# A change to a kernel

A Trainium2 kernel in Tile. Each change is traced through the code before it is run; then its result is given, and at the end why.

## The inputs

From the reference program:

~~~python
D_MODEL = 1024
BATCH = 1
SEQ = 512
DEPTH = 2
N_MIXERS = 2
EXPAND = 2
D_INNER = EXPAND * D_MODEL
M_HEADS = 4
M_HEAD_DIM = D_INNER // M_HEADS
CONV_WIDTH = 4
G_HEADS = 4
G_KEY_DIM = D_INNER // 2
G_KEY_HEAD = G_KEY_DIM // G_HEADS
G_VAL_HEAD = D_INNER // G_HEADS
G_GATE_RANK = 16
G_GATE_TAU = 16.0
G_IN_WIDTH = 2 * G_KEY_DIM + 2 * D_INNER + G_GATE_RANK
CHUNK = 64
NORM_EPS = 1e-6
N_MLSTM_LAYERS = (DEPTH + 1) // 2
N_GLA_LAYERS = DEPTH // 2
kernel_name = 'hybrid_mlstm_gla_sandwich'
_drawn_inputs = setup_inputs
def setup_inputs(seed: int = 0) -> dict:
    key = jax.random.key(seed)
    ks = jax.random.split(key, 24)
    nA, nB, E, D = N_MLSTM_LAYERS, N_GLA_LAYERS, D_INNER, D_MODEL
    def nrm(k, shape, scale=1.0):
        return jax.random.normal(k, shape, jnp.float32) * scale
    f_bias = jnp.linspace(3.0, 6.0, M_HEADS, dtype=jnp.float32)[None, :] + nrm(ks[10], (nA, M_HEADS), 0.1)
    i_bias = nrm(ks[11], (nA, M_HEADS), 0.1)
    return {
        'x': nrm(ks[0], (BATCH, SEQ, D)),
        'pre_norm_w': 1.0 + nrm(ks[1], (DEPTH, D), 0.02),
        'post_norm_w': 1.0 + nrm(ks[2], (DEPTH, D), 0.02),
        'm_w_in': nrm(ks[3], (nA, D, 2 * E), D ** -0.5),
        'm_conv_w': nrm(ks[4], (nA, CONV_WIDTH, E), CONV_WIDTH ** -0.5),
        'm_conv_b': nrm(ks[5], (nA, E), 0.02),
        'm_wq': nrm(ks[6], (nA, M_HEADS, M_HEAD_DIM, M_HEAD_DIM), M_HEAD_DIM ** -0.5),
        'm_wk': nrm(ks[7], (nA, M_HEADS, M_HEAD_DIM, M_HEAD_DIM), M_HEAD_DIM ** -0.5),
        'm_wv': nrm(ks[8], (nA, M_HEADS, M_HEAD_DIM, M_HEAD_DIM), M_HEAD_DIM ** -0.5),
        'm_w_gate': nrm(ks[9], (nA, 3 * E, 2 * M_HEADS), 0.1 * (3 * E) ** -0.5),
        'm_b_gate': jnp.concatenate([i_bias, f_bias], axis=-1),
        'm_norm_w': 1.0 + nrm(ks[12], (nA, E), 0.02),
        'm_skip': 1.0 + nrm(ks[13], (nA, E), 0.02),
        'm_w_out': nrm(ks[14], (nA, E, D), E ** -0.5),
        'g_w_in': nrm(ks[15], (nB, D, G_IN_WIDTH), D ** -0.5),
        'g_w_gate_up': nrm(ks[16], (nB, G_GATE_RANK, G_KEY_DIM), G_GATE_RANK ** -0.5),
        'g_b_gate': nrm(ks[17], (nB, G_KEY_DIM), 0.1),
        'g_norm_w': 1.0 + nrm(ks[18], (nB, E), 0.02),
        'g_w_out': nrm(ks[19], (nB, E, D), E ** -0.5),
    }
def setup_inputs(seed=0):
    import zlib
    import numpy as np
    out = dict(_drawn_inputs(seed))
    spreads = {}
    factors = {}
    for name, (base, spread) in spreads.items():
        noise = np.random.default_rng([zlib.crc32(name.encode()), seed]).standard_normal(out[name].shape)
        drawn = base * np.exp(spread * noise) if base else spread * noise
        out[name] = __import__('jax').numpy.asarray(drawn.astype(out[name].dtype))
    for name, factor in factors.items():
        out[name] = (out[name] * factor).astype(out[name].dtype)
    return out
~~~

## The kernel

This version passes the check below. Parts that the changes do not touch are left out, as marked.

~~~python
from contextlib import ExitStack
import numpy as np
import concourse.bass as bass
import concourse.tile as tile
from concourse import mybir
from concourse._compat import with_exitstack
F32 = mybir.dt.float32
F32R = mybir.dt.float32r
I32 = mybir.dt.int32
AF = mybir.ActivationFunctionType
ALU = mybir.AluOpType
AX = mybir.AxisListType
P = 128
T = 512
D = 1024
E = 2048
KD = D // P
KE = E // P
NH = 4
HT = 4
EPS = 1e-6
NEG = -1.0e30
OFF = [0, 512, 896, 1152]
WID = [512, 384, 256, 128]
SW = 1280
PV_PRE = 0
PV_POST = 16
PV_CW = 32
PV_CB = 96
PV_MNW = 112
PV_SKIP = 128
PV_GB = 144
PV_GNW = 152
PV_BI = 168
PV_BF = 169
NPV = 170
MAX_HALF = 32.0
NT2 = 59
LA = 3
FLA = 2
HLA = 6
NRAW = 3
def exact_scores(nc, A, G, qraw, kraw, sq, masks, tmps, pss, mm, lvl_masks):
    for i in range(2):
        nc.sync.dma_start(masks[i], lvl_masks[i])
    e, sc = tmps
    for h in range(NH):
        nc.vector.memset(A[h], 0.0)
        for lv, half in enumerate([256, 128, 64, 32, 16, 8, 4, 2, 1, 0]):
            for i in range(2):
                g, q, k = (z[2 * h + i] for z in (G, qraw, kraw))
                if half == 0:
                    nc.vector.tensor_copy(sq[i], q)
                    nc.vector.tensor_copy(sq[2 + i], k)
                    continue
                gb = g.rearrange("p (b t) -> p b t", t=2 * half)
                nc.vector.tensor_sub(e.rearrange("p (b t) -> p b t", t=2 * half), gb,
                                     gb[:, :, half - 1:half].broadcast_to(list(gb.shape)))
                nc.scalar.activation(e, e, AF.Abs)
                nc.scalar.activation(e, e, AF.Exp, scale=-1.0 / 16)
                nc.vector.tensor_mul(sq[i], q, e)
                nc.vector.tensor_mul(sq[2 + i], k, e)
            if half >= P:
                for sb in range(4):
                    s0 = sb * P
                    if s0 % (2 * half) >= half:
                        continue
                    t0 = s0 - s0 % (2 * half) + half
                    ps = pss[sb % 2]
                    for i in range(2):
                        mm(ps[:, 0:half], sq[2 + i][:, s0:s0 + P], sq[i][:, t0:t0 + half], i == 0, i == 1)
                    a0 = OFF[sb] + t0 - s0
                    nc.scalar.mul(A[h][:, a0:a0 + half], ps[:, 0:half], 1.0 / 16)
                continue
            m = masks[(lv - 2) // 4][:, (lv - 2) % 4 * P:((lv - 2) % 4 + 1) * P]
            for sb in range(4):
                ps = pss[sb % 2]
                sl = slice(sb * P, (sb + 1) * P)
                for i in range(2):
                    mm(ps[:, 0:P], sq[2 + i][:, sl], sq[i][:, sl], i == 0, i == 1)
                nc.scalar.mul(sc[:, sl], ps[:, 0:P], 1.0 / 16)
                nc.vector.copy_predicated(A[h][:, OFF[sb]:OFF[sb] + P], m, sc[:, sl])
@with_exitstack
def tile_mlstm_gla(ctx, tc, xT, pvec, cst, wg, wgv, w_min, w_qk, w_v, w_mout,
                   w_gqk, w_gr, w_gu, w_gv, w_gz, w_gout, pw, lvl_masks, out):
    nc = tc.nc
    cp = ctx.enter_context(tc.tile_pool(name="cp", bufs=1))
    wp = ctx.enter_context(tc.tile_pool(name="wp", bufs=3))
    tp = ctx.enter_context(tc.tile_pool(name="tp", bufs=1))
    dp = ctx.enter_context(tc.tile_pool(name="dp", bufs=1, space=bass.MemoryType.DRAM))
    pp = ctx.enter_context(tc.tile_pool(name="pp", bufs=1, space=bass.MemoryType.PSUM))
    ctx.enter_context(tc.manual_schedule(engines={mybir.EngineType.PE, mybir.EngineType.Activation,
                                                  mybir.EngineType.DVE}))
    def t2(name, dt=F32):
        return tp.tile([P, T], dt, tag="t2", bufs=NT2, name=name)
    def t2s(name, n, dt=F32):
        return [t2(f"{name}{i}", dt) for i in range(n)]
    def t5(name, dt=F32):
        return tp.tile([P, SW], dt, tag="t5", bufs=7, name=name)
    def psum(name):
        return pp.tile([P, T], F32, tag="ps", bufs=8, name=name)
    def mm(out, lhsT, rhs, start, stop, more=False):
        nc.tensor.matmul(out, lhsT=lhsT, rhs=rhs, start=start, stop=stop, skip_group_check=more)
    HALF = [slice(0, T // 2), slice(T // 2, T)]
    FULL = slice(0, T)
    table = [None]
    def use(name):
        if table[0] != name:
            nc.scalar.preload_act_table_set(name)
            table[0] = name
    LNEXP, SILU = "natural_log_exp_and_others", "silu_and_others"
    def split(hi, lo, src):
        nc.scalar.copy(hi, src)
        nc.vector.tensor_sub(lo, src, hi.bitcast(F32))
    jobs, laters, steps, spare = [], [], [], []
    def job(fn, *srcs, n=1, b=0, la=LA):
        jobs.append((fn, srcs, n, b, la))
    def later(k, fn):
        laters.append([k, fn])
    def load_raw(src):
        raw = wp.tile([P, 1024], F32, tag="raw", name="raw")
        nc.sync.dma_start(raw, src)
        return raw
    def split_chunk(raw, kind):
        if kind == "ring":
            hi = wp.tile([P, 1024], F32R, tag="whi", bufs=4, name="whi")
            lo = wp.tile([P, 1024], F32R, tag="wlo", bufs=4, name="wlo")
        elif kind == "keep":
            hi, lo = t5("khi", F32R)[:, 0:1024], t5("klo", F32R)[:, 0:1024]
        else:
            hi, lo = t2s("khi", 2, F32R), t2s("klo", 2, F32R)
            for i in range(2):
                split(hi[i], lo[i], raw[:, i * T:(i + 1) * T])
            return hi, lo
        split(hi, lo, raw)
        return [hi[:, 0:T], hi[:, T:]], [lo[:, 0:T], lo[:, T:]]
    def part(w, off, n):
        return w[off // T][:, off % T:off % T + n]
    def run_jobs():
        srcs = [x for j in jobs for x in j[1]]
        loads = [(i, x) for i, s in enumerate(srcs) for x in s["loads"]]
        got = [[] for _ in srcs]
        formed, ready = [], []
        n = dict(load=0, live=0)
        def load_some():
            while n["load"] < len(loads):
                i, (ap, home) = loads[n["load"]]
                if home is None and n["live"] == NRAW or home and i > len(ready) + HLA:
                    break
                if home is None:
                    got[i].append(load_raw(ap))
                    n["live"] += 1
                else:
                    got[i].append(home())
                    nc.sync.dma_start(got[i][-1], ap)
                n["load"] += 1
        def form_some():
            while len(formed) < min(len(ready) + 1 + FLA, len(srcs)):
                load_some()
                i = len(formed)
                s = srcs[i]
                if len(got[i]) < len(s["loads"]):
                    break
                formed.append(s["form"](*got[i]) if s["form"] else got[i][0])
                n["live"] -= s["free"][0]
        used = 0
        for fn, ss, steps_n, b, la in jobs:
            used += len(ss)
            while len(ready) < min(used + la, len(srcs)):
                form_some()
                i = len(ready)
                ready.append(split_chunk(formed[i], srcs[i]["kind"]))
                if srcs[i]["after"]:
                    srcs[i]["after"]()
                n["live"] -= srcs[i]["free"][1]
            due = [x for x in laters if x[0] <= 1]
            for x in laters:
                x[0] -= 1
            for x in due:
                laters.remove(x)
                x[1]()
            for _ in range(steps_n):
                if steps:
                    steps.pop(0)()
            for _ in range(b):
                if spare:
                    spare.pop(0)()
            fn(*ready[used - len(ss):used])
        assert not steps and not laters and not spare
        jobs.clear()
    def source(loads, kind="ring", form=None, after=None, free=(0, 1)):
        return dict(loads=loads, kind=kind, form=form, after=after, free=free)
    ring = lambda ap: source([(ap, None)])
    use(SILU)
    xt = t2s("x", KD)
    pv = cp.tile([P, NPV], F32, name="pv")
    nc.scalar.dma_start(pv, pvec)
    def col(i, rows=P):
        return pv[0:rows, i:i + 1]
    raw0 = [wp.tile([P, 1024], F32, tag="raw", name="raw") for _ in range(2)]
    cs = cp.tile([P, 4 * P + 20], F32, name="cs")
    def load_half(i, j):
        sl = slice(j * T, (j + 1) * T)
        nc.sync.dma_start(raw0[i][:, sl], w_min[i][:, sl])
    for k in range(KD):
        nc.sync.dma_start(xt[k], xT[k * P:(k + 1) * P])
        if k < 2:
            load_half(k, 0)
        elif k == 3:
            load_half(0, 1)
            load_half(1, 1)
    nc.sync.dma_start(cs, cst)
    ident = cs[:, 0:P]
    ones_f = cs[:, P:2 * P]
    selg = cs[:, 3 * P:4 * P]
    csr = cp.tile([P, 3 * P + 20], F32R, name="csr")
    ident_r = csr[:, 0:P]
    ones_r = csr[:, P:2 * P]
    mneg_r = csr[:, 2 * P:3 * P]
    sel_r = csr[:, 3 * P:3 * P + 20]
    epst = cp.tile([P, 1], F32, name="epst")
    nc.vector.memset(epst, EPS)
    tiny = cp.tile([P, 1], F32, name="tiny")
    nc.vector.memset(tiny, 1e-37)
    warm = t2("warm", F32R)
    nc.vector.memset(warm.bitcast(F32), 0.0)
    wps = psum("warm")
    for _ in range(9):
        mm(wps, warm[:, 0:P], warm, True, True)
    def rstd_of(accs, n, sl=FULL):
        ps = psum("ssq")[:, sl]
        for i, acc in enumerate(accs):
            mm(ps, ones_f, acc[:, sl], i == 0, i == len(accs) - 1)
        rs = t2("rs")
        use(LNEXP)
        nc.scalar.activation(rs[:, sl], ps, AF.Ln, bias=epst, scale=1.0 / n)
        nc.scalar.activation(rs[:, sl], rs[:, sl], AF.Exp, scale=-0.5)
        return rs
    def add_square(acc, src, sl=FULL, eng=nc.vector):
        sq = t2("sq")
        nc.scalar.square(sq[:, sl], src)
        if acc is None:
            return sq
        eng.tensor_add(acc[:, sl], acc[:, sl], sq[:, sl])
        return acc
    def proj(ps, chunk, rhi, rlo, start=True, stop=True, sl=FULL):
        whi, wlo = chunk
        n = len(rhi)
        for k in range(n):
            wh, wl = part(whi, k * P, P), part(wlo, k * P, P)
            mm(ps, wh, rhi[k][:, sl], start and k == 0, False)
            mm(ps, wh, rlo[k][:, sl], False, False)
            mm(ps, wl, rhi[k][:, sl], False, stop and k == n - 1)
    def natural(pss, chunk, base, lhi, llo, total):
        whi, wlo = chunk
        for kk in range(2):
            k = base + kk
            wh, wl = whi[kk], wlo[kk]
            for st in range(4):
                tb = slice(st * P, (st + 1) * P)
                mm(pss[st], lhi[k][:, tb], wh, k == 0, False)
                mm(pss[st], lhi[k][:, tb], wl, False, False)
                mm(pss[st], llo[k][:, tb], wh, False, k == total - 1)
# ... lines 264 to 266 left out
    def first_mm(i, k):
        (whi, wlo), ps = first[i], fps[i]
        wh, wl = part(whi, k * P, P), part(wlo, k * P, P)
        mm(ps, wh, ghi[k], k == 0, False)
        mm(ps, wh, glo[k], False, False)
        mm(ps, wl, ghi[k], False, k == KD - 1)
    def split_half(raw, hl, i):
        sl = slice(i * T, (i + 1) * T)
        split(hl[0][:, sl], hl[1][:, sl], raw[:, sl])
    wfirst = [[wp.tile([P, 1024], F32R, tag=t, bufs=4, name=t) for t in ("whi", "wlo")] for _ in range(2)]
# ... lines 277 to 296 left out
    uc_d = dp.tile([KE, P, T], F32, name="uc_d")
    gacc = psum("gacc")
    gcount = [0]
    def gate_add(w, hi, lo):
        for r in (hi, lo):
            mm(gacc[0:16, :], w, r, gcount[0] == 0, False)
            gcount[0] += 1
    vg = cp.tile([P, NH, 4, 8], F32, name="vg")
    vmean = cp.tile([P, 4 * NH], F32, name="vmean")
    def v_gate_load(h, g):
        if g < 2 and h == 0:
            st["wv5", g] = t5("wv")
        st["wv", h, g] = st["wv5", g // 2 % 2][:, g % 2 * T:(g % 2 + 1) * T]
        nc.sync.dma_start(st["wv", h, g], wgv[h, g:g + 1, :].broadcast_to([P, T]))
    def v_gate(h, g, i):
        j, w, o = t2("vp"), st["wv", h, g], vg[:, h, i, g:g + 1]
        if (g + i) % 2 and (h < NH - 1 or g < 4):
            nc.gpsimd.tensor_mul(j, V[h][i], w)
            later(2, lambda: nc.scalar.activation(j, j, AF.Copy, accum_out=o))
        else:
            nc.vector.scalar_tensor_tensor(j, V[h][i], 1.0, w, op0=ALU.mult, op1=ALU.mult, accum_out=o)
        if i == 3 and g + 4 < 8:
            v_gate_load(h, g + 4)
    def v_gates(h):
        for g in (0, 1, 2, 3):
            v_gate_load(h, g)
        spare.extend([lambda g=g, i=i: v_gate(h, g, i) for g in range(8) for i in range(4)])
    def v_gates_end():
        for h in range(1, NH):
            nc.vector.tensor_add(vg[:, 0], vg[:, 0], vg[:, h])
        for i in range(4):
            mm(gacc[0:8, i * P:(i + 1) * P], vg[:, 0, i, :], ident, False, i == 3)
    A = [None] * NH
    V = [None] * NH
    st = {}
    uh, ul, ch, cl, q, kq = ({} for _ in range(6))
    def u_split(n, src):
        uh[n], ul[n] = t2("uhi", F32R), t2("ulo", F32R)
        split(uh[n], ul[n], src)
# ... lines 336 to 341 left out
        def act():
            uc = t2("uc")
            use(SILU)
            nc.scalar.activation(uc, c, AF.Silu)
            ch[n], cl[n] = t2("chi", F32R), t2("clo", F32R)
            split(ch[n], cl[n], uc)
            us = t2("us")
            nc.scalar.mul(us, uc, col(PV_SKIP + n))
            nc.sync.dma_start(uc_d[n], us)
        later(1, act)
    def u_scaled(ns, pss):
        us = t2s("u32", len(ns))
        for u, ps in zip(us, pss):
            nc.vector.tensor_mul(u, ps, st["rsx"])
        for n, u in zip(ns, us):
            u_split(n, u)
        steps.extend([lambda n=n, u=u: u_conv(n, u) for n, u in zip(ns, us)])
    def h_step(ks):
        hs = t2s("hf", len(ks))
        for k, hf in zip(ks, hs):
            nc.vector.scalar_tensor_tensor(hf, xt[k], col(PV_PRE + k), st["rsx"], op0=ALU.mult, op1=ALU.mult)
        for k, hf in zip(ks, hs):
            split(hhi[k], hlo[k], hf)
# ... lines 365 to 386 left out
    def v_evac(h, pss):
        V[h] = t2s(f"V{h}", 4)
        for i in range(4):
            nc.scalar.activation(V[h][i], pss[i], AF.Copy, accum_out=vmean[:, 4 * h + i:4 * h + i + 1])
        c = vmean[:, 4 * h:4 * h + 4]
        nc.vector.tensor_scalar_mul(c, c, -1.0 / T)
        v_gates(h)
    def v_job(h, c):
        def run(chunk):
            if c == 0:
                st["v"] = [psum("v") for _ in range(4)]
            pss = st["v"]
            natural(pss, chunk, 2 * c, [uh[4 * h + i] for i in range(4)], [ul[4 * h + i] for i in range(4)], 4)
            if c == 1:
                later(1, lambda: v_evac(h, pss))
        job(run, ring(w_v[2 * h + c]), n=1, b=4)
# ... lines 403 to 416 left out
            def gates():
                for e in range(2):
                    n = 4 * h + 2 * c + e
                    gate_add(wgr[:, 16 * which + n, :], *d[n])
            later(2 if h else 3, gates)
        job(run, ring(w_qk[which, 2 * h + c]), n=1, b=(1, 4, 4, 6)[h])
    def score(h):
        A[h] = t5(f"A{h}")
        for sb in range(4):
            ps = psum("sc")
# ... lines 427 to 441 left out
        def run(chunk):
            ps = psum("z")
            proj(ps, chunk, *((ghi, glo) if early else (hhi, hlo)))
            def evac():
                zs[i] = t2(f"z{i}")
                if early:
                    nc.vector.tensor_mul(zs[i], ps, st["rsx"])
                else:
                    nc.scalar.copy(zs[i], ps)
                raw_z.append(i)
            later(1, evac)
        job(run, ring(w_min[16 + i]), n=n, b=b)
    def silu_z():
        use(SILU)
        for i in raw_z:
            nc.scalar.activation(zs[i], zs[i], AF.Silu)
        raw_z.clear()
# ... lines 459 to 473 left out
    br = tp.tile([P, T], F32R, tag="br", name="br")
    ac = cp.tile([P, 4 * R16], F32, name="ac")
    g = {}
    def rows(name):
        g[name] = t2(name)[0:R16, :]
        return g[name]
    def gates1():
        v_gates_end()
        nc.vector.memset(br.bitcast(F32), 0.0)
        nc.vector.memset(rows("zr"), 0.0)
        nc.scalar.copy(rows("gs"), gacc[0:16, :])
# ... lines 485 to 505 left out
    def gates3():
        nc.scalar.copy(br[0:16, :], g["bb"])
        nc.scalar.copy(br[64:80, :], g["mrow"])
        nc.vector.tensor_sub(br[32:48, :], g["bb"], br[0:16, :].bitcast(F32))
        nc.vector.tensor_sub(br[96:112, :], g["mrow"], br[64:80, :].bitcast(F32))
        aps = psum("aps")
        for sb in range(4):
            nc.tensor.transpose(aps[:, sb * R16:(sb + 1) * R16], g["ar"][:, sb * P:(sb + 1) * P],
                                ident[0:R16, 0:R16])
        nc.vector.tensor_copy(ac, aps[:, 0:4 * R16])
    yhi, ylo = [None] * KE, [None] * KE
    S, VS, EM = {}, {}, {}
    def split_scores(h):
        S[h] = t5("shi", F32R), t5("slo", F32R)
        split(*S[h], A[h])
    W = {}
    def decay(h):
        use(LNEXP)
        W[h] = t5("w")
        for sb in range(4):
            ps = psum("dm")
# ... lines 527 to 536 left out
    def weigh(h):
        nc.vector.tensor_mul(A[h], A[h], W[h])
    def split_v(h):
        VS[h] = t2s("vhi", 4, F32R), t2s("vlo", 4, F32R)
        for i in range(4):
            hi, lo = VS[h][0][i], VS[h][1][i]
            vm = vmean[:, 4 * h + i:4 * h + i + 1]
            nc.scalar.activation(hi, V[h][i], AF.Identity, bias=vm)
            nc.vector.scalar_tensor_tensor(lo, V[h][i], vm, hi.bitcast(F32), op0=ALU.add, op1=ALU.subtract)
    def attend(ps, h, vt):
        vs = slice(vt * P, (vt + 1) * P)
        (shi, slo), (vhi, vlo) = S[h], VS[h]
        for sb in range(4):
            o = ps[:, sb * P:T]
            sl = slice(OFF[sb], OFF[sb] + WID[sb])
            mm(o, vhi[sb][:, vs], shi[:, sl], sb == 0, False)
            mm(o, vhi[sb][:, vs], slo[:, sl], False, False)
            mm(o, vlo[sb][:, vs], shi[:, sl], False, sb == 3)
# ... lines 555 to 578 left out
    def m_scale(h):
        HC[h] = t2s("hc", 4)
        for vt in range(4):
            n = 4 * h + vt
            nc.vector.scalar_tensor_tensor(HC[h][vt], NUM[h][vt], col(PV_MNW + n), zs[n], op0=ALU.mult, op1=ALU.mult)
    def load_uc(n):
        st["uc", n] = t2("ucr")
        nc.sync.dma_start(st["uc", n], uc_d[n])
    def m_skip(h):
        for vt in range(4):
            n = 4 * h + vt
            if vt < 2:
                load_uc(n + 2)
            nc.gpsimd.tensor_mul(zs[n], st["uc", n], zs[n])
    def m_rstd(h):
        ps = psum("ssq")
        mm(ps, ones_f, ACC[h], True, True)
        rs = t2("rs")
        use(LNEXP)
        nc.vector.scalar_tensor_tensor(rs, ps, 1.0 / T, E2[h], op0=ALU.mult, op1=ALU.add)
        nc.scalar.activation(rs, rs, AF.Ln, bias=tiny)
        nc.scalar.activation(rs, rs, AF.Exp, scale=-0.5)
        st["rs", h] = rs
    def g_rstd(h):
        st["rs", h] = rstd_of([ACC[h]], T)
    def m_y(h, vts):
        for vt in vts:
            nc.vector.tensor_mul(HC[h][vt], HC[h][vt], st["rs", h])
        for vt in vts:
            nc.vector.tensor_add(HC[h][vt], HC[h][vt], zs[4 * h + vt])
    def y_split(h, vts):
        for vt in vts:
            n = 4 * h + vt
            yhi[n], ylo[n] = t2(f"yhi{n}", F32R), t2(f"ylo{n}", F32R)
            split(yhi[n], ylo[n], HC[h][vt])
# ... lines 614 to 642 left out
    OUT = {}
    NF = 3
    KP = KD // 2
    def pair(t):
        return t.rearrange("p (a t) -> p a t", a=2)
    def out_full(n, mid=None):
        def run(chunk):
            for half in range(2):
                OUT["ps", n, half] = psum("op")[:, HALF[half]]
                proj(OUT["ps", n, half], chunk, yhi[0:8], ylo[0:8], True, False, HALF[half])
                if mid and half == 0:
                    mid()
        job(run, ring(w_mout[2 * n]))
    def out_job(n, c, half, after=None):
        sl = HALF[half]
        def run(chunk):
# ... lines 659 to 664 left out
            if c == 1:
# ... lines 666 to 668 left out
                nc.scalar.mul(pair(OUT["o", half, n // 2])[:, n % 2, :], ps, col(PV_POST + n))
            if after:
                after()
        job(run, ring(w_mout[2 * n + c]))
    def residual(half):
        sl = HALF[half]
        xr = {}
        def load(k):
            if k < KP:
                xr[k] = t2("xr")
                nc.sync.dma_start(pair(xr[k]), x_rows(k, half))
        def rstd():
            rs = rstd_of([OUT["acc", half]], D, sl)
            OUT["rs", half] = rs[:, sl].unsqueeze(1).broadcast_to([P, 2, T // 2])
            load(0)
            load(1)
        def add(k):
            o = lambda i: OUT["o", half, i]
            if k < KP:
                nc.vector.tensor_mul(pair(o(k)), pair(o(k)), OUT["rs", half])
            if k > 1:
                x1_done(k - 2, pair(o(k - 2)), half)
            if 1 <= k <= KP:
                nc.vector.tensor_add(o(k - 1), o(k - 1), xr[k - 1])
                load(k + 1)
        return rstd, add
    def out_stage(early, after_half, done=0, ahead=0):
        for n in range(done, NF):
            out_full(n, early if n == done else None)
        for n in range(NF, NF + ahead):
            out_job(n, 0, 0)
        for half in range(2):
            for n in range(KD):
                if n >= NF + ahead * (half == 0):
                    out_job(n, 0, half)
                out_job(n, 1, half, after_half if (n, half) == (0, 1) else None)
# ... lines 705 to 714 left out
    x1_d = dp.tile([4, P, D], F32, name="x1_d")
    ghi2, glo2 = [None] * KD, [None] * KD
    def x_rows(k, half):
        return xT[2 * k * P:2 * (k + 1) * P, HALF[half]].rearrange("(a p) t -> p a t", p=P)
    acc2 = {}
    def x1_done(kp, x1, half):
# ... lines 721 to 733 left out
        def turn():
            ps, xn = psum("xt"), t2("xn")
            for j in range(2):
                for i in range(2):
                    nc.tensor.transpose(ps[:, (2 * j + i) * P:(2 * j + i + 1) * P],
                                        x1[:, i, j * P:(j + 1) * P], ident)
            nc.scalar.copy(xn, ps)
            nc.sync.dma_start(x1_d[2 * half:2 * half + 2, :, kp * 256:(kp + 1) * 256].rearrange("j p c -> p j c"),
                              xn.rearrange("p (j c) -> p j c", j=2))
        later(2, turn)
    def after_half0():
        rstd, add = residual(0)
        steps.append(rstd)
        for k in range(KP + 2):
            steps.extend([lambda k=k: add(k), lambda: None])
# ... lines 749 to 752 left out
    def gla_weights(i, part):
        if i + part == 0:
            wgrr = st["wgrr"] = t2("wgrr")[:, 0:128].rearrange("p (a b) -> p a b", b=16)
            nc.sync.dma_start(wgrr, w_gr)
            st["wg5"] = t5("wrst", F32R), t5("guw", F32R)
        wr, gw = st["wg5"]
        if part:
# ... lines 760 to 762 left out
            nc.vector.tensor_sub(guw[i][64:96], gur[64:96], guw[i][64:96].bitcast(F32))
            return
        wrst[i] = wr[:, 384 * i:384 * (i + 1)].rearrange("p (k a b c) -> p k a b c", k=4, a=3, b=2)
        gur = st["gur"] = t2("gur")
# ... lines 767 to 772 left out
    rst = tp.tile([96, T], F32R, tag="br", name="rst")
    rs1 = cp.tile([P, T], F32, name="rs1")
    rcol = cp.tile([P, 4], F32, name="rcol")
    def low_rank(half):
        sl = HALF[half]
        ps = psum("rps")[0:96, sl]
        for k in range(KD):
            lw = wrst[k // 4][:, k % 4].rearrange("p a b c -> p (a b c)")
            mm(ps, lw, ghi2[k][:, sl], k == 0, False)
            mm(ps, lw, glo2[k][:, sl], False, k == KD - 1)
        st["rps", half] = ps
    def low_rank_evac(half):
        sl = HALF[half]
        r = t2("r")[0:96, sl]
        nc.vector.tensor_mul(r, st["rps", half], rs1[0:96, sl])
        nc.scalar.copy(rst[:, sl], r)
        nc.vector.tensor_sub(rst[32:64, sl], r[32:64], rst[32:64, sl].bitcast(F32))
    def pre_rstd(half):
        sl = HALF[half]
        ps = psum("ssq")[:, sl]
        for i in range(2):
            mm(ps, ones_f, pair(acc2[half])[:, i, :], i == 0, i == 1)
        use(LNEXP)
        nc.scalar.activation(rs1[:, sl], ps, AF.Ln, bias=epst, scale=1.0 / D)
        nc.scalar.activation(rs1[:, sl], rs1[:, sl], AF.Exp, scale=-0.5)
    def rstd_columns():
        ps = psum("rc")
        for i in range(4):
            nc.tensor.transpose(ps[:, i * P:(i + 1) * P], rs1[:, i * P:(i + 1) * P], ident)
        nc.vector.tensor_copy(rcol, ps.rearrange("p (a b) -> p a b", b=P)[:, :, 0])
    G = [None] * 8
    nref = cp.tile([P, 8], F32, name="nref")
    psc, nsc, pbi, nbi = (cp.tile([P, 8], F32, name=f"gx{i}") for i in range(4))
# ... lines 806 to 827 left out
    def gqk(which, j, chunk, sl=FULL):
        raw = (qraw, kraw)[which]
        if raw[j] is None:
            raw[j] = t2("qkraw")
        ps = psum("gqk")[:, sl]
        proj(ps, chunk, ghi2, glo2, True, True, sl)
        return lambda: nc.vector.tensor_mul(raw[j][:, sl], ps, rs1[:, sl])
    def gscale(which, j):
        e = t2("e")
        use(LNEXP)
        if which == 0:
            nc.scalar.activation(e, G[j], AF.Exp, scale=psc[:, j:j + 1], bias=pbi[:, j:j + 1])
        else:
            nc.scalar.activation(e, G[j], AF.Exp, scale=nsc[:, j:j + 1], bias=nbi[:, j:j + 1])
        if j < 4 and sqk[j // 2] is None:
            sqk[j // 2] = t2s(f"sqk{j // 2}", 4)
        nc.vector.tensor_mul(sqk[j // 2 % 2][2 * which + j % 2], (qraw, kraw)[which][j], e)
    def gscore(h):
        sq = sqk[h % 2]
        A[h] = t5(f"GA{h}")
        for sb in range(4):
            ps = psum("gsc")
            o = ps[:, 0:WID[sb]]
            for i in range(2):
                mm(o, sq[2 + i][:, sb * P:(sb + 1) * P], sq[i][:, sb * P:T], i == 0, i == 1)
            nc.scalar.mul(A[h][:, OFF[sb]:OFF[sb] + WID[sb]], o, 1.0 / 16)
            d = A[h][:, OFF[sb]:OFF[sb] + P]
            nc.gpsimd.affine_select(d, d, pattern=[[1, P]], compare_op=ALU.is_ge, fill=0.0, base=0,
                                    channel_multiplier=-1)
    kept = {}
    def kept_a(w, j, kind, la=LA):
        def run(chunk):
            kept[w, j] = chunk
            later(1, gqk(w, j, chunk, HALF[0]))
        job(run, source([(w_gqk[w, j], None)], kind), n=2, la=la)
    def kept_b(w, j):
        job(lambda: later(2, gqk(w, j, kept[w, j], HALF[1])))
    head = [(0, 0), (1, 0), (0, 1), (1, 1), (0, 2)]
    job(lambda: pre_rstd(0), n=0)
    kept_a(*head[0], "keep")
    job(lambda: (rstdB(), steps.extend([lambda k=k: addB(k) for k in range(KP + 2)])), n=0)
    kept_a(*head[1], "keep")
    kept_a(*head[2], "keep2")
    job(lambda: low_rank(0), n=2)
    kept_a(*head[3], "keep2", 1)
    kept_a(*head[4], "keep2", 0)
    job(lambda: low_rank_evac(0), n=8, la=0)
    job(lambda: low_rank(1), la=0)
    kept_b(*head[0])
    job(lambda: pre_rstd(1))
    job(lambda: low_rank_evac(1))
    kept_b(*head[1])
    kept_b(*head[2])
    job(lambda: gate_up(0))
    kept_b(*head[3])
    job(lambda: gate_up(1))
    kept_b(*head[4])
    job(rstd_columns)
    def full_qk(w, j, after):
        def run(chunk):
            ev = gqk(w, j, chunk)
            later(1, lambda: (ev(), after and after()))
        job(run, ring(w_gqk[w, j]))
    rest = [(w, j) for h in range(NH) for w, j in ((0, 2 * h), (1, 2 * h), (0, 2 * h + 1), (1, 2 * h + 1))
            if (w, j) not in head]
    todo = [lambda: gate_up(2), lambda: (gscale(0, 0), gscale(1, 0)), lambda: gate_up(3),
            lambda: (gscale(0, 1), gscale(1, 1))]
    for j in range(2, 8):
        if j + 2 < 8:
            todo.append(lambda j=j: gate_up(j + 2))
        if j % 2 == 0:
            todo.append(lambda j=j: gscore(j // 2 - 1))
        if j < 7:
            todo.append(lambda j=j: (gscale(0, j), gscale(1, j)))
    for i, (w, j) in enumerate(rest):
        a, b = len(todo) * i // len(rest), len(todo) * (i + 1) // len(rest)
        full_qk(w, j, lambda fs=todo[a:b]: [f() for f in fs])
    def gv_job(h, c):
        def run(chunk):
            if c == 0:
                st["gv", h] = [psum("gv") for _ in range(4)]
            pss = st["gv", h]
            natural(pss, chunk, 2 * c, ghi2, glo2, 8)
            if c == 3:
                def evac():
                    VS[h] = t2s("gvhi", 4, F32R), t2s("gvlo", 4, F32R)
                    for i in range(4):
                        hi, lo = VS[h][0][i], VS[h][1][i]
                        nc.scalar.activation(hi, pss[i], AF.Identity, scale=rcol[:, i:i + 1])
                        nc.vector.scalar_tensor_tensor(lo, pss[i], rcol[:, i:i + 1], hi.bitcast(F32),
                                                       op0=ALU.mult, op1=ALU.subtract)
                later(1, evac)
        job(run, ring(w_gv[h, c]))
    mx = cp.tile([P, 1], F32, name="mx")
    mx1 = cp.tile([1, 1], F32, name="mx1")
    wide = cp.tile([1, 1], I32, name="wide")
    def range_test():
        mxp = psum("mxp")
        nc.tensor.transpose(mxp[0:1, 0:P], mx, ident)
        nc.vector.reduce_max(mx1, mxp[0:1, 0:P], axis=AX.X)
        nc.vector.tensor_scalar(wide, mx1, scalar1=MAX_HALF, scalar2=None, op0=ALU.is_gt)
    def branch():
        pss = [psum("lv") for _ in range(2)]
        for ps in pss:
            nc.vector.memset(ps[:, 0:1], 0.0)
        flag = nc.values_load(wide[0:1, 0:1], min_val=0, max_val=1)
        with tc.If(flag):
            exact_scores(nc, A, G, qraw, kraw, sqk[0], [t.bitcast(I32) for t in sqk[1][0:2]], sqk[1][2:4],
                         pss, mm, lvl_masks)
        table[0] = None
    def g_att(h):
        pt = t2s("pt", 4)
        acc = None
        for vt in range(4):
            n = 4 * h + vt
            ps = psum("o")
            attend(ps, h, vt)
            nc.vector.scalar_tensor_tensor(pt[vt], ps, col(PV_GNW + n), zs[n], op0=ALU.mult, op1=ALU.mult)
            acc = add_square(acc, ps)
        HC[h], ACC[h] = pt, acc
    def g_y(h, vt):
        n = 4 * h + vt
        y = HC[h][vt]
        nc.vector.tensor_mul(y, y, st["rs", h])
        if h < 2:
            Y[0, n] = y
            nc.gpsimd.tensor_sub(y[:, HALF[1]], y[:, HALF[1]], y[:, HALF[0]])
        else:
            Y[1, n - 8] = y
    def gz_job(n):
        def run(chunk):
            ps = psum("gz")
            proj(ps, chunk, ghi2, glo2)
            zs[n] = t2(f"gz{n}")
            nc.vector.tensor_mul(zs[n], ps, rs1)
            def act():
                use(SILU)
                nc.scalar.activation(zs[n], zs[n], AF.Silu)
            later(1, act)
        job(run, ring(w_gz[n]))
    job(lambda: nc.vector.reduce_max(mx, nref, axis=AX.X), n=0)
    gz_job(0)
    job(lambda: (range_test(), gscale(0, 7), gscale(1, 7)))
    gz_job(1)
    job(lambda: gscore(NH - 1))
    gz_job(2)
    job(branch)
    gz_job(3)
    for c in range(4):
        gv_job(0, c)
    job(lambda: split_scores(0))
    for h in range(NH):
        if h + 1 < NH:
            for c in range(4):
                gv_job(h + 1, c)
        if h == NH - 1:
            job(lambda: [operand("2", k, Y[1, k]) for k in range(4)], n=0)
            job(lambda: [combine(k, nc.gpsimd) for k in range(4)], n=0)
        job(lambda h=h: g_att(h))
        if h + 1 < NH:
            gz_job(4 * h + 4)
            job(lambda h=h: (g_rstd(h), split_scores(h + 1)), n=0)
            for i in range(1, 4):
                gz_job(4 * h + 4 + i)
                job(lambda h=h, i=i: (g_y(h, i - 1), g_y(h, 3) if i == 3 else None))
                if h == 2:
                    job(lambda i=i: [operand("1", k, Y[0, k]) for k in range((0, 2, 5)[i - 1], (2, 5, 8)[i - 1])], n=0)
    OPS, Y = {}, {}
    def operand(name, k, src):
        OPS[name, k] = t2("yhi", F32R), t2("ylo", F32R)
        split(*OPS[name, k], src)
    def combine(k, eng):
        y1, y2 = Y[0, k], Y[1, k]
        a, b = HALF
        eng.tensor_sub(y1[:, b], y2[:, b], y1[:, b])
        eng.tensor_sub(y1[:, a], y1[:, b], y1[:, a])
        eng.tensor_sub(y2[:, a], y2[:, a], y1[:, b])
    def operand4(c):
        OPS["4", c] = t2("yhi", F32R), t2("ylo", F32R)
        for i in range(2):
            split(*(z[:, HALF[i]] for z in OPS["4", c]), Y[1, 2 * c + i][:, HALF[0]])
    def block(name, k):
        what, half = {"P1": ("1", 0), "P5": ("1", 1), "P2": ("2", 0), "P3": ("2", 1),
                      "P7": ("3", 0), "P6": ("3", 1), "P4": ("4", k % 2)}[name]
        return [z[:, HALF[half]] for z in OPS[what, k // 2 if what == "4" else k]]
    bank, sums, parts = {}, {}, {}
    def product(name, to, chunks, tb, c0=0):
        if (to, tb) not in bank:
            bank[to, tb] = psum("op")
        ps = bank[to, tb]
        for c, (whi, wlo) in enumerate(chunks):
            for i in range(2):
                k = 2 * (c0 + c) + i
                yh, yl = (z[:, tb * P:(tb + 1) * P] for z in block(name, k))
                more = name in ("P6", "P7", "P4", "P3")
                mm(ps, yh, whi[i], k == 0 and not more, False, more)
                mm(ps, yh, wlo[i], False, False, more)
                mm(ps, yl, whi[i], False, k == 7, more)
    sm, raw11, raw12 = ([None] * 4 for _ in range(3))
    sub = nc.gpsimd.tensor_sub
    def p1(c):
        def f(a11):
            raw11[c] = a11
            return a11
        return source([(w_gout[0, 0, c], None)], form=f, free=(0, 0))
    def p5(c):
        def f(a21, a22):
            nc.gpsimd.tensor_add(a21, a21, a22)
            sm[c] = a21
            return a21
        def to_s2():
            sub(sm[c], sm[c], raw11[c])
        return source([(w_gout[1, 0, c], lambda: t5("sm")[:, 0:1024]), (w_gout[1, 1, c], None)], form=f,
                      after=to_s2, free=(1, 1))
    def p2(c):
        def f(a12):
            raw12[c] = a12
            return a12
        def to_s4():
            sub(raw12[c], raw12[c], sm[c])
        return source([(w_gout[0, 1, c], None)], form=f, after=to_s4, free=(0, 0))
    def p7(c):
        def f(a22):
            sub(a22, a22, sm[c])
            return a22
        return source([(w_gout[1, 1, c], None)], form=f)
    SRC = {"P1": p1, "P5": p5, "P2": p2, "P7": p7, "P3": lambda c: source([], form=lambda: raw12[c]),
           "P6": lambda c: source([], form=lambda: sm[c], free=(0, 0)),
           "P4": lambda c: source([(w_gout[1, 1, c], None)], "t2")}
    TO = {"P1": "a", "P6": "a", "P7": "a", "P4": "a", "P5": "c", "P3": "c", "P2": "d"}
    def prod_job(name, c, n=1):
        def run(chunk):
            for tb in range(2):
                product(name, TO[name], [chunk], tb, c)
            if c == 3:
                later(1, AFTER[name])
        job(run, SRC[name](c), n=n)
    def keep_copy(name, to):
        for tb in range(2):
            sums[name, tb] = t2(name)
            nc.scalar.copy(sums[name, tb], bank[to, tb])
    ssq = cp.tile([P, 8], F32, name="ssq")
    rso = cp.tile([P, 4], F32, name="rso")
    res = {}
    def load_res(r):
        for m in range(2):
            res[r, m] = t2("xr")
            nc.sync.dma_start(res[r, m], x1_d[r, :, m * T:(m + 1) * T])
    def part_sum(r, m, src):
        junk = t2("sq")
        nc.scalar.activation(junk, src, AF.Square, accum_out=ssq[:, 2 * r + m:2 * r + m + 1])
    def part_scale(r, m, src, eng):
        if (r, m) not in parts:
            parts[r, m] = t2("o")
        eng.tensor_mul(parts[r, m], src, st["pw"][:, m * T:(m + 1) * T])
    def out_part(r, m, to, name, tb):
        parts[r, m] = t2("o")
        nc.vector.tensor_add(parts[r, m], bank[to, tb], sums[name, tb])
        part_sum(r, m, parts[r, m])
        part_scale(r, m, parts[r, m], nc.gpsimd)
    def row_done(r):
        c = rso[:, r:r + 1]
        use(LNEXP)
        nc.vector.tensor_add(c, ssq[:, 2 * r:2 * r + 1], ssq[:, 2 * r + 1:2 * r + 2])
        nc.scalar.activation(c, c, AF.Ln, bias=epst, scale=1.0 / D)
        nc.scalar.activation(c, c, AF.Exp, scale=-0.5)
        for m in (0, 1):
            o = parts[r, m]
            nc.vector.scalar_tensor_tensor(o, o, c, res[r, m], op0=ALU.mult, op1=ALU.add)
            nc.sync.dma_start(out[r * P:(r + 1) * P, m * T:(m + 1) * T], o)
    def after_p6():
        keep_copy("u2", "a")
        st["pw"] = t5("pw")[:, 0:D]
        nc.sync.dma_start(st["pw"], pw.broadcast_to([P, D]))
    def after_p7():
        for tb in range(2):
            out_part(2 + tb, 1, "a", "e5", tb)
    def after_p3():
        for tb in range(2):
            out_part(2 + tb, 0, "c", "u2", tb)
        row_done(2)
        row_done(3)
    AFTER = {"P1": lambda: keep_copy("e1", "a"), "P5": lambda: keep_copy("e5", "c"), "P6": after_p6,
             "P2": lambda: [out_part(tb, 0, "d", "e1", tb) for tb in range(2)], "P7": after_p7, "P3": after_p3}
    def tail_y(v):
        g_y(NH - 1, v)
        g_y(NH - 1, v + 1)
        for k in (4 + v, 5 + v):
            operand("2", k, Y[1, k])
    for c in range(4):
        prod_job("P1", c, n=2)
        prod_job("P5", c, n=2)
        if c == 0:
            job(lambda: (g_rstd(NH - 1), steps.extend(
                [lambda: tail_y(0), lambda: tail_y(2)]
                + [lambda k=k: (combine(k, nc.vector), combine(k + 1, nc.vector)) for k in (4, 6)]
                + [lambda k=k: (operand("3", k, Y[0, k]), operand("3", k + 1, Y[0, k + 1])) for k in range(0, 8, 2)]
                + [lambda c=c: operand4(c) for c in range(4)])), n=0)
    for name, c in (("P2", 0), ("P3", 0), ("P2", 1), ("P3", 1), ("P2", 2), ("P3", 2), ("P6", 0), ("P6", 1), ("P6", 2),
                    ("P6", 3), ("P2", 3), ("P7", 0), ("P7", 1), ("P7", 2), ("P7", 3)):
        prod_job(name, c)
    job(lambda: [load_res(r) for r in (2, 3)], n=0)
    prod_job("P3", 3)
    job(lambda: [load_res(r) for r in (0, 1)], n=0)
    hold = []
    def last_row(r):
        part_sum(r, 1, bank["a", r])
        part_scale(r, 1, bank["a", r], nc.vector)
        row_done(r)
    for c in range(4):
        job(lambda chunk, c=c: (hold.append(chunk), product("P4", "a", [chunk], 0, c)), SRC["P4"](c), n=2)
    job(lambda: (product("P4", "a", hold, 1), last_row(0), last_row(1)), n=13)
    run_jobs()
def _host(inputs):
    a = {k: np.ascontiguousarray(np.asarray(v)) for k, v in inputs.items()}
    cc = np.ascontiguousarray
    out = {}
    out["xT"] = cc(a["x"].reshape(T, D).T)
    pm = lambda v: v.reshape(-1, P).T
    c1 = lambda v: np.concatenate([np.repeat(v, 4), np.zeros(P - 16, np.float32)])[:, None]
    bg = a["m_b_gate"].reshape(8)
    out["pvec"] = cc(np.concatenate([
        pm(a["pre_norm_w"]), pm(a["post_norm_w"]), pm(a["m_conv_w"]), pm(a["m_conv_b"]),
        pm(a["m_norm_w"]), pm(a["m_skip"]), pm(a["g_b_gate"]), pm(a["g_norm_w"]),
        c1(bg[:4]), c1(bg[4:])], axis=1))
    cst = np.zeros((P, 4 * P + 20), np.float32)
    cst[:, 0:P] = np.eye(P)
    cst[:, P:2 * P] = 1.0
    s, t = np.meshgrid(np.arange(P), np.arange(P), indexing="ij")
    cst[:, 2 * P:3 * P] = np.where(t < s, NEG, 0.0)
    for h in range(4):
        for sb in range(4):
            j = 4 * h + sb
            for base in (0, 8):
                cst[base + h, 3 * P + j] = 1.0
                cst[base + 4 + h, 3 * P + 16 + j] = 1.0
            cst[j, 3 * P + 32:3 * P + 36] = (np.arange(4) >= sb)
            cst[j, 4 * P + j] = 1.0
            cst[32 + j, 4 * P + j] = 1.0
        cst[64 + 4 * h, 4 * P + 16 + h] = 1.0
        cst[96 + 4 * h, 4 * P + 16 + h] = 1.0
    out["cst"] = cst
    mg = a["m_w_gate"].reshape(48, P, 8)
    out["wg"] = cc(mg[:32].transpose(1, 0, 2))
    out["wgv"] = cc(a["m_w_gate"].reshape(3, 4, 512, 8)[2].transpose(0, 2, 1))
    wv = a["m_wv"].reshape(4, 512, 512)
    colc = lambda w, kt, n: cc(w.reshape(kt, P, w.shape[1] // n, n).transpose(2, 1, 0, 3).reshape(-1, P, kt * n))
    rowc = lambda w: cc(w.reshape(w.shape[0] // 256, 2, P, w.shape[1]).transpose(0, 2, 1, 3).reshape(-1, P, 1024))
    out["w_min"] = colc(a["m_w_in"].reshape(D, 2 * E), 8, P)
    out["w_qk"] = np.stack([np.concatenate([colc(a[n].reshape(4, 512, 512)[h], 4, 256) for h in range(4)])
                            for n in ("m_wq", "m_wk")])
    out["w_v"] = np.concatenate([rowc(wv[h]) for h in range(4)])
    outc = lambda w: cc(w.reshape(2, 8, P, 8, P).transpose(3, 0, 2, 1, 4).reshape(16, P, 1024))
    out["w_mout"] = outc(a["m_w_out"].reshape(E, D))
    gw = a["g_w_in"].reshape(D, 6160)
    out["w_gqk"] = np.stack([colc(gw[:, 0:1024], 8, P), colc(gw[:, 1024:2048], 8, P)])
    out["w_gr"] = cc(gw[:, 6144:].reshape(8, P, 16).transpose(1, 0, 2))
    out["w_gu"] = cc(a["g_w_gate_up"].reshape(16, 1024))
    out["w_gv"] = np.stack([rowc(cc(gw[:, 2048 + 512 * h:2048 + 512 * (h + 1)])) for h in range(4)])
    out["w_gz"] = colc(gw[:, 4096:6144], 8, P)
    out["w_gout"] = cc(a["g_w_out"].reshape(2, 4, 2, P, 2, T).transpose(4, 0, 1, 3, 2, 5).reshape(2, 2, 4, P, 1024))
    out["pw"] = cc(a["post_norm_w"][1:2])
    lm = np.zeros((8, P, P), np.int32)
    for i, half in enumerate([64, 32, 16, 8, 4, 2, 1]):
        lm[i] = (s // (2 * half) == t // (2 * half)) & (s % (2 * half) < half) & (t % (2 * half) >= half)
    lm[7] = s == t
    out["lvl_masks"] = lm.reshape(2, 4, P, P).transpose(0, 2, 1, 3).reshape(2, P, 4 * P)
    return {k: cc(v) for k, v in out.items()}
_INS = ["xT", "pvec", "cst", "wg", "wgv", "w_min", "w_qk", "w_v", "w_mout",
        "w_gqk", "w_gr", "w_gu", "w_gv", "w_gz", "w_gout", "pw", "lvl_masks"]
def kernel(**inputs):
    import concourse.bacc as bacc
    from concourse.bass_utils import run_bass_kernel_spmd
    host = _host(inputs)
    nc = bacc.Bacc("TRN2", target_bir_lowering=False, num_devices=1)
    arrays, args = {}, []
    for name in _INS:
        arr = host[name]
        arrays[f"in_{name}"] = arr
        args.append(nc.dram_tensor(f"in_{name}", arr.shape, mybir.dt.from_np(arr.dtype), kind="ExternalInput").ap())
    args.append(nc.dram_tensor("out_dram", (T, D), F32, kind="ExternalOutput").ap())
    with tile.TileContext(nc) as tc:
        tile_mlstm_gla(tc, *args)
    r = run_bass_kernel_spmd(nc, [arrays], core_ids=[0])
    return np.ascontiguousarray(r.results[0]["out_dram"]).reshape(1, T, D)
~~~

## The check

Each version is built for the chip and then run in the instruction-level simulator with its race detector on. The run must end, and the outputs must be finite and agree with the reference within bounds. A version can fail by a data race, a semaphore race, a deadlock, NaN or inf, wrong values, a read of memory that it has not written, or a refusal by the build. The simulator fills memory that was never written with NaN and refuses most reads of bytes that still belong to an earlier tile. Tile gives a tile its slot at its first write; tiles of one tag take their slots in the order in which the code first writes them, while other ready work may be reordered; a deadlock over slots is found when the kernel is built.

## Change 1, to the kernel above

~~~diff
--- before.py
+++ after.py
@@ -38,7 +38,7 @@
 NT2 = 59
 LA = 3
 FLA = 2
-HLA = 6
+HLA = 3
 NRAW = 3
 def exact_scores(nc, A, G, qraw, kraw, sq, masks, tmps, pss, mm, lvl_masks):
     for i in range(2):
@@ -1029,7 +1029,7 @@
         def f(a11):
             raw11[c] = a11
             return a11
-        return source([(w_gout[0, 0, c], None)], form=f, free=(0, 0))
+        return source([(w_gout[0, 0, c], lambda: t5("a11")[:, 0:1024])], form=f, free=(0, 0))
     def p5(c):
         def f(a21, a22):
             nc.gpsimd.tensor_add(a21, a21, a22)
@@ -1038,7 +1038,7 @@
         def to_s2():
             sub(sm[c], sm[c], raw11[c])
         return source([(w_gout[1, 0, c], lambda: t5("sm")[:, 0:1024]), (w_gout[1, 1, c], None)], form=f,
-                      after=to_s2, free=(1, 1))
+                      after=to_s2, free=(1, 0))
     def p2(c):
         def f(a12):
             raw12[c] = a12
@@ -1115,8 +1115,8 @@
         for k in (4 + v, 5 + v):
             operand("2", k, Y[1, k])
     for c in range(4):
-        prod_job("P1", c, n=2)
-        prod_job("P5", c, n=2)
+        prod_job("P1", c)
+        prod_job("P5", c)
         if c == 0:
             job(lambda: (g_rstd(NH - 1), steps.extend(
                 [lambda: tail_y(0), lambda: tail_y(2)]
~~~

### Trace

1. Hunks in order.
 - `HLA = 3` (was 6): how far ahead of `ready` a source with a home may be loaded.
 - `p1`: A11 chunks now load to `t5("a11")[:, 0:1024]` (tag "t5", 7 slots of [128,1280] F32) instead of a "raw" tile (3 slots).
 - `p5`: `free=(1, 0)`, so one fewer `live` decrement after the split.
 - `prod_job("P1"/"P5", c)`: n falls from 2 to 1, so `steps` drain more slowly.

2. Does `live` still balance? P1 now has a home, so `n["live"] += 1` is skipped, and its `free=(0, 0)` subtracts nothing. P5 has home `sm` plus one raw A22: +1 at load, -1 at form, after `nc.gpsimd.tensor_add(a21, a21, a22)`, the last reader of that raw. The removed second decrement belonged to A11, read by `to_s2`. P2 (+1, 0,0) still pairs with P3 (no load, -1). The count matches physical raw tiles.

3. Can the smaller HLA leave `formed[i]` missing? The block is `i > len(ready) + HLA`; forming stops at index len(ready)+2. A home at ready+3 is still admitted, so the bound never stops a needed source. On the raw side, P2_0 to P2_2 can fill all 3 live places; P2_3 waits until P3_0 is split, which needs no load. This closes with `while len(formed) < min(len(ready) + 1 + FLA, len(srcs))`.

4. Is A11 written before it is read, under the right name? `nc.sync.dma_start(got[i][-1], ap)` fills columns 0:1024; `f(a11)` returns that slice and sets `raw11[c]`. The split reads 1024 columns and `to_s2` reads the same slice on GpSimd, in SBUF. Columns 1024 to 1279 are never read. P1_c forms before P5_c's `after`, so `raw11[c]` is set.

5. Do seven t5 slots suffice? Number sources gz12=z, gz13=z+1, gz14=z+2, gz15=z+3, P1_0=z+4, P5_0=z+5, P1_1=z+6, and so on to P5_3=z+11. A home at i is admitted once len(ready) reaches i-3; a job ending at used u calls with ready up to u+2.
 - gv(3,2): ready z+1 admits a11_0. gv(3,3): z+2 admits sm_0. gz12: z+3 admits a11_1. The raw limit could only make these later.
 - Held then: A[3], S[2] (2), a11_0, sm_0, a11_1, making 6. A[0..2], S[0], S[1] have had their last readers.

6. `split_scores(3)` follows: shi takes slot 7, and slo needs an S[2] slot, freed by `g_att(2)`, whose job is earlier. After it A[3] is finished too.
 - gz13: sm_1 at z+4. gz14: a11_2 at z+5. Held: S[3] (2), a11_0, sm_0, a11_1, sm_1, a11_2, making 7.
 - gz15: sm_2 at ready z+6 needs an eighth. Is a11_0 done? len(ready) reaches z+6 only after source z+5, P5_0, has been split and its `to_s2` traced, in gz14's preparation. The a11_0 slot is therefore freed by earlier instructions.

7. Last trips: a11_3 is admitted at z+7 during P1_0's preparation, after the `g_att(3)` job, which ends S[3]; two slots open. sm_3 at z+8 takes the other. `pw`, after P6_3, meets only four live sm tiles. No first write depends on a reader that itself needs that write, so no slot cycle forms.

8. Are the slower `steps` ready in time? The `c == 0` job queues 12: 2 tail_y, 2 combine, 4 operand "3", 4 operand4. The six jobs P1_1 to P5_3 now pop six: tail_y(0), tail_y(2), both combines, operand "3" for k 0-3. P2_0 and P3_0 pop k 4-7; P2_1, P3_1, P2_2, P3_2 pop operand4(0..3).
 - P2_2 first reads ("2",4), made at P1_1. P6_0 first reads ("3",0) after P3_2. P4 reads "4" much later. `steps.pop(0)()` runs before `fn`, and the queue is empty by P6_0, so `assert not steps` holds.

9. Does the delay overfill "t2" (59)? At P5_3's end: OPS "2" 16, "3" 8, Y[0,4..7] 4, Y[1] 8, e1 2, near 38, since OPS "1" is spent. Delayed operands allocate after more of OPS "1" has gone, and the early peak does not rise. From P6 on the set is as before.

10. Order inside a queue: the combines still follow tail_y and precede operands "3" and "4", so Y is read and overwritten in the same sequence. Bank "a" still goes keep_copy e1, then P6. Some helper bodies (`run`, `score`, `out_job`) are partly left out; none shows in the tail's accounting.

11. Weighing: the riskiest access is the sm_2 load into a11_0's slot, closed by `sub(sm[c], sm[c], raw11[c])` being traced before ready reaches z+6. No fault was found; the forecast is a pass, residual doubt resting on scheduler slot handling.

Verdict before the run: it passes the check (chance of passing: 88 in 100).

### Result

The version passed the check.

## Why change 1 passed

A near version deadlocked:

~~~text
DeadlockException: Deadlock detected!
Tile raw_8703 (needed by I-8704, InstDMACopy from kernel.py::122) is waiting for a slot of tag 'raw' (without tag= or offset=, a tile's tag is its name) of pool 'wp' (bufs=3); all of that tag's slots are held by raw_8433, raw_8482, raw_8649.
Tile shi_8381 (needed by I-8383, InstTensorCopy from kernel.py::113) is waiting for a slot of tag 't5' of pool 'tp' (bufs=7); all of that tag's slots are held by GA3_6190, a11_8183, a11_8217, a11_8338, sm_8185, sm_8219, sm_8340.
If the tiles on a line above must be live at the same time, raise bufs= for their tag or give some of them another tag.
  line 1209, in kernel: with tile.TileContext(nc) as tc:
~~~

From that version to this one:

~~~diff
--- before.py
+++ after.py
@@ -39,5 +39,5 @@
 LA = 3
 FLA = 2
-HLA = 6
+HLA = 3
 NRAW = 3
 def exact_scores(nc, A, G, qraw, kraw, sq, masks, tmps, pss, mm, lvl_masks):
~~~

The place most likely to break is `split_scores(3)`. It needs two "t5" slots, and A[3] stays live until that split has read it.

Let gz12 be source z, which makes P1_0 source z+4 and P5_2 source z+9. The rule comes from the code: `home and i > len(ready) + HLA` stops a home load. While gz12 is prepared, the last `len(ready)` tested is z+3.

With `HLA = 6`, sources up to z+9 are admitted: three a11 and three sm, before `split_scores(3)` is traced. With A[3] that makes seven. The message lists exactly these, GA3, three a11 and three sm, as the holders that `shi_8381` waits on.

None can go. GA3 needs this split, and each a11 needs its P1 split and `sub(sm[c], sm[c], raw11[c])`, while each sm is held still longer, for its P6 split and `sub(a22, a22, sm[c])`; all of these wait for P1 or P5 splits on ScalarE and VectorE, which come later in the manually scheduled order. The raw line is likely a follow-on.

With `HLA = 3` the limit is z+6: a11_0, sm_0, a11_1. Those three, A[3] and S[2]'s two tiles make six. shi takes the seventh, and slo takes one that `g_att(2)` frees.

On a chip. No chip run of this version is shown, and a pass in the simulator leaves that open.

The trace in hindsight. Steps 5 and 6 decided it, counting six held slots before `split_scores(3)`, then seven, with sm_2 the eighth. The recount agrees: z+3 admits z+6, and a11_0 is finished once P5_0 (z+5) is split, in gz14's preparation. Step 11 named the sm_2 load as riskiest; the near version's message puts the tight point earlier, at shi, which step 6 also closed. Step 9's 38 adds up (16+8+4+8+2), but its claim about the early "t2" peak was not counted in full. The pass settles that doubt and the raw accounting of steps 2 and 3 for the build.

To carry over. When a change gives prefetched loads a slot in a tag that other tiles share, count, at each first write of that tag, how many prefetches the look-ahead bound has already admitted, and check that the tile about to be written does not need a slot held by something that only later code frees.
